# A change to a kernel

A Trainium2 kernel in raw Bass. Each change is traced through the code before it is run; then its result is given, and at the end why.

## The inputs

From the reference program:

~~~python
D_MODEL = 2048
BATCH = 1
SEQ = 256
DEPTH = 1
MLSTM_HEADS = 8
MLSTM_QK_DIM = D_MODEL // 16
MLSTM_V_DIM = D_MODEL // 8
MLSTM_QK_WIDTH = MLSTM_HEADS * MLSTM_QK_DIM
MLSTM_WIDTH = MLSTM_HEADS * MLSTM_V_DIM
CHUNK = 128
CONV_WIDTH = D_MODEL
CONV_K = 3
D_FF = ((8 * D_MODEL // 3 + 255) // 256) * 256
EPS = 1e-6
IN_SIZES = (MLSTM_QK_WIDTH, MLSTM_QK_WIDTH, MLSTM_WIDTH, MLSTM_WIDTH,
            MLSTM_HEADS, MLSTM_HEADS,
            CONV_WIDTH, CONV_WIDTH, CONV_WIDTH,
            D_MODEL, D_MODEL)
IN_WIDTH = sum(IN_SIZES)
kernel_name = "hybrid_mlstm_shortconv_gated_block"
_drawn_inputs = setup_inputs
def setup_inputs(seed: int = 0) -> dict:
    key = jax.random.key(seed)
    ks = jax.random.split(key, 16)
    f32 = jnp.float32
    nrm = lambda k, shape, scale: (jax.random.normal(k, shape, f32) * scale).astype(f32)
    x = jax.random.normal(ks[0], (BATCH, SEQ, D_MODEL), f32)
    norm_mix = 1.0 + nrm(ks[1], (DEPTH, D_MODEL), 0.02)
    w_in = nrm(ks[2], (DEPTH, D_MODEL, IN_WIDTH), D_MODEL ** -0.5)
    b_igate = nrm(ks[3], (DEPTH, MLSTM_HEADS), 0.1)
    b_fgate = (jnp.linspace(3.0, 6.0, MLSTM_HEADS, dtype=f32)[None, :]
               + nrm(ks[4], (DEPTH, MLSTM_HEADS), 0.1))
    conv_w = nrm(ks[5], (DEPTH, CONV_K, CONV_WIDTH), CONV_K ** -0.5)
    mh_norm = 1.0 + nrm(ks[6], (DEPTH, MLSTM_WIDTH), 0.02)
    w_branch_a = nrm(ks[7], (DEPTH, MLSTM_WIDTH, D_MODEL), MLSTM_WIDTH ** -0.5)
    w_branch_b = nrm(ks[8], (DEPTH, CONV_WIDTH, D_MODEL), CONV_WIDTH ** -0.5)
    w_out = nrm(ks[9], (DEPTH, D_MODEL, D_MODEL), D_MODEL ** -0.5)
    norm_ffn = 1.0 + nrm(ks[10], (DEPTH, D_MODEL), 0.02)
    w_gate = nrm(ks[11], (DEPTH, D_MODEL, D_FF), D_MODEL ** -0.5)
    w_up = nrm(ks[12], (DEPTH, D_MODEL, D_FF), D_MODEL ** -0.5)
    w_down = nrm(ks[13], (DEPTH, D_FF, D_MODEL), D_FF ** -0.5)
    norm_final = 1.0 + nrm(ks[14], (D_MODEL,), 0.02)
    return {"x": x, "norm_mix": norm_mix, "w_in": w_in, "b_igate": b_igate, "b_fgate": b_fgate,
            "conv_w": conv_w, "mh_norm": mh_norm, "w_branch_a": w_branch_a,
            "w_branch_b": w_branch_b, "w_out": w_out, "norm_ffn": norm_ffn,
            "w_gate": w_gate, "w_up": w_up, "w_down": w_down, "norm_final": norm_final}
def setup_inputs(seed=0):
    import zlib
    import numpy as np
    out = dict(_drawn_inputs(seed))
    spreads = {}
    factors = {'b_igate': 64.0, 'mh_norm': 8.0, 'norm_ffn': 4.4, 'norm_final': 7.775}
    for name, (base, spread) in spreads.items():
        noise = np.random.default_rng([zlib.crc32(name.encode()), seed]).standard_normal(out[name].shape)
        drawn = base * np.exp(spread * noise) if base else spread * noise
        out[name] = __import__('jax').numpy.asarray(drawn.astype(out[name].dtype))
    for name, factor in factors.items():
        out[name] = (out[name] * factor).astype(out[name].dtype)
    return out
~~~

## The kernel

This version passes the check below. Parts that the changes do not touch are left out, as marked.

~~~python
from contextlib import ExitStack
import numpy as np
import concourse.bass as bass
from concourse import mybir
ALU = mybir.AluOpType
ACT = mybir.ActivationFunctionType
AX = mybir.AxisListType
F32 = mybir.dt.float32
F32R = mybir.dt.float32r
P = 128
COLS = 512
RAW_SLOTS = 4
SPLIT_SLOTS = 2
KB = 4
MASKED = -1e30
STEPS = "ssSsSsSs"
# ... lines 17 to 23 stand in the diff
    main, other = (0, 4) if odd else (4, 0)
    names = ("P2", "Q5", "Q3", "Q4")
    others = ("P1", "P6", "P7", "FREE")
    return {n: main + k for k, n in enumerate(names)} | {n: other + k for k, n in enumerate(others)}
def starts(turn):
    return isinstance(turn, int) and turn == 0
class Chunk:
    def __init__(self, at, turn=0, stride=0):
        self.at, self.turn, self.stride = at, turn, stride
    def count(self, more):
        return self.at + more + self.turn * self.stride
    def landed(self, other=0):
        return 16 * ((self.at - other) // RAW_SLOTS + 1) + self.turn * (16 * self.stride // RAW_SLOTS)
    def next(self):
# ... lines 38 to 44 left out
def hybrid_block(nc, x, norm_mix, w_in, b_igate, b_fgate, conv_w, mh_norm, w_branch_a, w_branch_b,
                 w_out, norm_ffn, w_gate, w_up, w_down, norm_final, out):
    _, SEQ, D = x.shape
    H = b_igate.shape[1]
    DK, DV = D // 16, D // 8
    CHUNK = 128
    RT = SEQ // P
    KC = D // P
    F = w_gate.shape[2]
    FC = F // P
    NB = D // COLS
    FB = F // COLS
# ... lines 57 to 63 left out
    C_CC, C_CX = C_CB + D, C_CB + 2 * D
    C_GA, C_GB = C_CB + 3 * D, C_CB + 4 * D
# ... lines 66 to 72 left out
    G_FFN = G_OUT + NB * BC
    G_DOWN = G_FFN + 2 * FB * BC
    G_END = G_DOWN + FC
# ... lines 76 to 88 left out
    with ExitStack() as ctx:
        BASE = -(-nc.sbuf_base // 64) * 64
        CH = KB * COLS * 4
        AT = KC * SEQ * 4
        RING = BASE
        R1 = RING + (RAW_SLOTS + 2 * SPLIT_SLOTS) * CH
        R2 = R1 + 2 * AT
        R3 = R2 + 2 * AT
        Z = R3 + 2 * AT
        def at(name, shape, dt, offset):
            return nc.alloc_sbuf_tensor_at(name, shape, dt, offset=offset)
# ... lines 100 to 102 left out
        xT_hi, xT_lo = at("xT_hi", [P, KC, SEQ], F32R, R1), at("xT_lo", [P, KC, SEQ], F32R, R1 + AT)
        cuT_hi, cuT_lo = at("cuT_hi", [P, KC, SEQ], F32R, R2), at("cuT_lo", [P, KC, SEQ], F32R, R2 + AT)
        hmT_hi, hmT_lo = at("hmT_hi", [P, KC, SEQ], F32R, R3), at("hmT_lo", [P, KC, SEQ], F32R, R3 + AT)
        xn = at("xn", [P, RT, D], F32, R2)
# ... lines 107 to 115 left out
        actT = at("actT", [P, FC, SEQ], F32, Z)
        x1 = at("x1", [P, RT, D], F32, R2 + AT)
        FORMS = 22
        HALF_CH = 3 * COLS * 4
        s = R1
# ... lines 121 to 127 left out
        c_gate, c_up = at("c_gate", [P, RT, COLS], F32, s), at("c_up", [P, RT, COLS], F32, s + 4096)
# ... lines 129 to 132 left out
        vx = at("vx", [P, RT, H, DV + 1], F32, Z)
        sq_x = at("sq_x", [P, D], F32, Z)
        vec_rows = at("vec_rows", [96, P], F32, Z + 8192)
        wg_raw = at("wg_raw", [P, KC, 2 * H], F32, Z + 8192 + 512)
        s = Z + VX
# ... lines 138 to 154 left out
        s += 9216
        inter = at("inter", [P, DV + 1], F32, s)
        num = at("num", [P, DV + 1], F32, s + 1056)
        mT_hi, mT_lo = at("mT_hi", [P, KC, SEQ], F32R, Z), at("mT_lo", [P, KC, SEQ], F32R, Z + AT)
        gate = at("gate", [P, RT, COLS], F32, Z + 2 * AT)
        prod = at("prod", [P, RT, COLS], F32, Z + 2 * AT + 4096)
        merged = at("merged", [P, RT, COLS], F32, Z + 2 * AT + 8192)
        f_raw[1] = at("f_raw1", [P, KB, SEQ], F32, Z + 2 * AT + 8192)
        f_raw[3] = at("f_raw3", [P, KB, SEQ], F32, Z + 2 * AT)
        form_raw1 = at("form_raw1", [P, 12, P], F32, Z)
        a_hi, a_lo = at("a_hi", [P, 2, 2, SEQ], F32R, R3), at("a_lo", [P, 2, 2, SEQ], F32R, R3 + AT)
        ND = len(DOWN_S)
        down_form_hi = at("down_form_hi", [P, 4 * ND, P], F32R, R3 + 4096)
# ... lines 168 to 176 stand in the diff
        ident = at("ident", [P, P], F32, s)
        causal = at("causal", [P, P], F32, s + 512)
        vecT = at("vecT", [P, 96], F32, s + 1024)
        ones = at("ones", [64, P], F32R, s + 1408)
        cols = at("cols", [P, 6, H], F32, s + 1920)
        head_cols = at("head_cols", [P, 2, 6], F32, s + 2112)
        gate_bias = at("gate_bias", [H, 2], F32, s + 2176)
        half = at("half", [P, 2 * H], F32, s + 2208)
        ss = at("ss", [P, 2 * H], F32, s + 2272)
        rstd = at("rstd", [P, 2 * H], F32, s + 2336)
        ss1 = at("ss1", [P, RT, NB], F32, s + 2400)
        ssx = at("ssx", [P, 2, RT], F32, s + 2432)
        r_x = at("r_x", [P, 2, RT], F32, s + 2464)
# ... lines 190 to 196 left out
        ps = ctx.enter_context(nc.psum_tensor("ps", [P, 8, COLS], F32))
# ... lines 198 to 202 left out
        hi_used, lo_used = sem("hi_used"), sem("lo_used")
# ... lines 204 to 228 left out
        act_turned, act_out_of = sem("act_turned"), sem("act_out_of")
# ... lines 230 to 234 left out
        p1_out, u_step, bank_done, c_step = sem("p1_out"), sem("u_step"), sem("bank_done"), sem("c_step")
# ... lines 236 to 239 left out
        extra_out, main_out = sem("extra_out"), sem("main_out")
        down_done, y_sum, y_squared, y_total = sem("down_done"), sem("y_sum"), sem("y_squared"), sem("y_total")
        eps_set, y_rstd, y_gained = sem("eps_set"), sem("y_rstd"), sem("y_gained")
# ... lines 243 to 250 left out
        FIRST_S = STEPS.index("S")
        FORM_AT = (0, 10, 22)
        F_BLOCKS = NB - 1
        DN = FC // 2
        D_LAST = DOWN_S[-1]
        EXTRA_STEPS, MAIN_STEPS = 8, 4
        def down_chunk(c):
            return Chunk(G_DOWN + c)
        def is_down_s(c):
            return c < 2 * DN and c % DN in DOWN_S
        def down_turns(c):
            return S_TURNS * FB + c // DN * ND + DOWN_S.index(c % DN)
        def s_chunk_before(c):
            if c == DOWN_S[0]:
                return Chunk(G_FFN + LAST_S, FB - 1, 2 * BC)
            d = DOWN_S.index(c % DN)
            return down_chunk(c // DN * DN + DOWN_S[d - 1] if d else DN * (c // DN - 1) + D_LAST)
# ... lines 268 to 271 left out
        def _(sp):
            def load(chunk, source):
                if not (isinstance(chunk.turn, int) and chunk.count(0) < RAW_SLOTS):
                    sp.wait_ge(lo_split, chunk.count(1 - RAW_SLOTS))
# ... lines 276 to 278 left out
                sp.dma_start(dst, source).then_inc(raw_landed[chunk.raw], 16)
# ... lines 280 to 283 left out
            def load_x(g):
                sp.dma_start(xn[:, :, g * COLS:(g + 1) * COLS],
                             x_rows[:, :, g * COLS:(g + 1) * COLS]).then_inc(x_landed[g], 16)
            sp.dma_start(vec_rows[V_MIX:V_MIX + KC, :], kp(norm_mix)).then_inc(small_landed[0], 16)
            load_x(0)
            sp.dma_start(vec_rows[V_MH:V_MH + KC, :], kp(mh_norm)).then_inc(small_landed[0], 16)
            sp.dma_start(vec_rows[V_FN:V_FN + KC, :], kp(norm_ffn)).then_inc(small_landed[0], 16)
            sp.dma_start(vec_rows[V_TAP:V_TAP + TAPS * KC, :],
                         conv_w.rearrange("o j (k p) -> (o j k) p", p=P)).then_inc(small_landed[0], 16)
            for q in range(BC):
                if q == 0:
                    for b in range(2):
                        part = w_raw[:, 0, b * CH // 8:(b + 1) * CH // 8]
                        sp.dma_start(part.rearrange("p (k n) -> p k n", k=KB // 2),
# ... lines 298 to 303 left out
            sp.dma_start(wg_raw[:], w_in_k[:, :, C_GATES:C_GATES + 2 * H]).then_inc(small_landed[1], 16)
            sp.dma_start(gate_bias[:, 0:1], b_igate.rearrange("o h -> h o")).then_inc(small_landed[2], 16)
            sp.dma_start(gate_bias[:, 1:2], b_fgate.rearrange("o h -> h o")).then_inc(small_landed[2], 16)
# ... lines 307 to 309 left out
            with sp.Fori(0, 4) as i:
                load_block(G_V, i, BC, w_in_k, C_V + i * COLS)
            with sp.Fori(0, NB) as i:
                for n, c in enumerate((C_CB, C_CC, C_CX)):
                    load_block(G_CONV + n * BC, i, 3 * BC, w_in_k, c + i * COLS)
            with sp.Fori(0, NB) as i:
                load_block(G_O, i, BC, w_in_k, C_O + i * COLS)
            with sp.Fori(1, NB + 1) as i:
# ... lines 318 to 321 left out
            sp.wait_ge(lo_used, G_OUT)
            sp.dma_start(x1[:], x_rows).then_inc(x_again, 16)
            for q in range(1, BC):
                load(Chunk(G_OUT + BC + q), w_out_k[:, q * KB:(q + 1) * KB, COLS:2 * COLS])
            with sp.Fori(2, NB) as i:
# ... lines 327 to 329 left out
            def load_pair(i):
                for j in range(2 * BC):
                    c = Chunk(G_FFN + j, i, 2 * BC)
                    sp.wait_ge(lo_split, c.count(1 - RAW_SLOTS))
                    for u, w in ((1, w_gate_k), (0, w_up_k)):
                        sp.dma_start(raw_units[:, c.raw, :, u, :],
                                     halves(w)[:, :, PAIR_OF[j], bass.ds(i * COLS, COLS)]).then_inc(
                                         pair_landed[c.raw], 16)
            def load_down(c):
                k, col = c % DN * 2, c // DN * 2 * COLS
                chunk = down_chunk(c)
                sp.wait_ge(lo_split, chunk.count(1 - RAW_SLOTS))
                sp.dma_start(w_raw[:, chunk.raw, :].rearrange("p (k n) -> p k n", k=2),
                             w_down_k[:, k:k + 2, col:col + 2 * COLS]).then_inc(raw_landed[chunk.raw], 16)
            with sp.Fori(0, FB) as i:
# ... lines 345 to 352 stand in the diff
            for r in range(RT):
                for n in range(NB // 2):
                    c = (NB // 2 + n) * COLS
                    if r == 0:
                        sp.wait_ge(y_left, n + 1)
                        sp.dma_start(out_rows[:, r, n * COLS:(n + 1) * COLS],
                                     y[:, r, n * COLS:(n + 1) * COLS]).then_inc(stored[0], 16)
                    sp.wait_ge(y_right, r * (NB // 2) + n + 1)
                    sp.dma_start(out_rows[:, r, c:c + COLS], y[:, r, c:c + COLS]).then_inc(stored[r], 16)
            sp.wait_ge(stored[0], 16 * NB)
            sp.wait_ge(stored[1], 16 * NB // 2)
            sp.wait_ge(stored_left, 16)
        @block.gpsimd
        def _(pool):
# ... lines 367 to 379 left out
            def rstd_of(mean, source, total, result, squared, width, done):
                nc.gpsimd.tensor_scalar(out=total, in0=source, scalar1=1.0 / width, scalar2=EPS,
                                        op0=ALU.mult, op1=ALU.add).then_inc(mean, 1)
                pool.wait_ge(mean, squared)
                nc.gpsimd.tensor_tensor(out=result, in0=total, in1=half[:, 0:result.shape[1]],
                                        op=ALU.pow).then_inc(done, 1)
            pool.wait_ge(setup, 4)
            for r in range(RT):
                pool.wait_ge(x_squared, r + 1)
                rstd_of(x_mean, ssx[:, 0, r:r + 1], ssx[:, 1, r:r + 1], r_x[:, 0, r:r + 1], r + 1, D, x_rstd)
# ... lines 390 to 409 left out
            rstd_of(x1_mean, sums[:], sums[:], r_x[:, 1, :], 1, D, x1_rstd)
            def down_forms(d):
                k = 2 * DOWN_S[d]
                raw = down_form_raw[:, d % 2]
                if d == 0:
                    pool.wait_ge(lo_used, G_DOWN)
                    pool.wait_ge(act_out_of, 2 * FB - 2)
                if d >= 2:
                    pool.wait_ge(down_form_lo_done, d - 1)
                nc.gpsimd.tensor_tensor(out=raw[:, 0:2, :], in0=actT[:, k, :].rearrange("p (a t) -> p a t", a=2),
                                        in1=actT[:, k:k + 2, P:2 * P], op=ALU.subtract).then_inc(down_form_step, 1)
                pool.wait_ge(down_form_step, 3 * d + 1)
                nc.gpsimd.tensor_tensor(out=raw[:, 2, :], in0=raw[:, 1, :], in1=actT[:, k, 0:P],
                                        op=ALU.subtract).then_inc(down_form_step, 1)
                pool.wait_ge(down_form_step, 3 * d + 2)
                nc.gpsimd.tensor_tensor(out=raw[:, 3, :], in0=raw[:, 2, :], in1=actT[:, k + 1, 0:P],
                                        op=ALU.add).then_inc(down_form_step, 1)
# ... lines 427 to 433 left out
        def _(act):
            copy = lambda o, i, **kw: nc.scalar.activation(o, i, ACT.Copy, **kw)
            def split(chunk, landed=None):
                if landed is None:
                    act.wait_ge(raw_landed[chunk.raw], chunk.landed(2 * FB * BC if chunk.at >= G_DOWN else 0))
# ... lines 439 to 444 left out
            def take(chunk, pair, dst, func=ACT.Copy):
                act.wait_ge(lo_used, chunk.count(1))
# ... lines 447 to 520 left out
            def v_turn(i):
                for n in range(2):
# ... lines 523 to 530 left out
                    act.wait_ge(lo_used, c.count(1))
# ... lines 532 to 644 left out
            def pair_split(j, i):
# ... lines 646 to 651 left out
                if not (starts(i) and j == FIRST_S):
                    last = max(k for k in range(-2 * BC, j) if STEPS[k] == "S")
                    act.wait_ge(lo_used, Chunk(G_FFN + last, i, 2 * BC).count(1))
# ... lines 655 to 672 left out
            for n in range(NB):
# ... lines 674 to 686 left out
                for r in range(RT):
                    if n + r > 0:
                        act.wait_ge(x1_squared, n * RT + r)
                    nc.scalar.activation(prod[:, 0, :], x1[:, r, n * COLS:(n + 1) * COLS], ACT.Square,
                                         accum_out=ss1[:, r, n:n + 1]).then_inc(x1_squared, 1)
            def act_taken(d, h, bank):
                act.wait_ge(act_turned, d * 2 + h + 1)
                copy(actT[:, bass.ds(d * KB + h * 2, 2), :],
                     ps[:, bank, :].rearrange("p (k t) -> p k t", k=2)).then_inc(act_out_of, 1)
            def silu(i, r):
                act.wait_ge(c_step, (1, 5)[r] + i * 5)
                nc.scalar.activation(c_gate[:, r, :], c_gate[:, r, :], ACT.Silu,
                                     scale=r_x[:, 1, r:r + 1]).then_inc(silu_done, 1)
            def ffn_turn(i, odd, last=False):
                first = starts(i)
                banks = pair_banks(odd)
                for j in range(2 * BC):
                    if j == LAST_S + 1:
                        act.wait_ge(lo_used, Chunk(G_FFN + LAST_S, i, 2 * BC).count(1))
# ... lines 706 to 709 left out
                        copy(c_gate[:, 0, :], ps[:, banks["P1"], :]).then_inc(p1_out, 1)
                    if j < 2 * BC - 1:
                        pair_split(j + 1, i)
                    elif last:
                        split(Chunk(G_DOWN))
# ... lines 715 to 726 left out
            def stage(c):
                if c >= 2:
                    act.wait_ge(lo_used, down_chunk(c).count(-1))
                k = c % DN * 2
                copy(a_hi[:, c % 2], actT[:, k:k + 2, :]).then_inc(a_hi_staged, 1)
            def down_split(c):
                chunk = down_chunk(c)
                if is_down_s(c):
                    turns = down_turns(c)
                    if c < DN:
                        d = DOWN_S.index(c)
                        act.wait_ge(down_form_step, 3 * (d + 1))
                        copy(down_form_hi[:, 4 * d:4 * d + 4, :], down_form_raw[:, d % 2]).then_inc(
                            down_form_hi_done, 1)
                    act.wait_ge(t_step, turns * T_STEPS + T_STEPS)
                    act.wait_ge(lo_used, s_chunk_before(c).count(1))
                    copy(t_hi[:], t_raw[:].rearrange("p u n -> p (u n)")).then_inc(t_hi_done, 1)
                split(chunk)
                stage(c)
            def squares(r, n, at_sum):
                act.wait_ge(y_sum, at_sum)
                nc.scalar.activation(sq_y[:, n % 2], x1[:, r, n * COLS:(n + 1) * COLS], ACT.Square,
                                     scale=float(D) ** -0.5, accum_out=ss_y[:, r, n:n + 1]).then_inc(y_squared, 1)
            def scaled(r, n):
                part = y[:, r, n * COLS:(n + 1) * COLS]
                copy(part, part, scale=r_x[:, 0, r:r + 1]).then_inc(y_left, 1)
            ffn_turn(0, False)
            with act.Fori(0, FB // 2 - 1) as i:
                ffn_turn(i * 2 + 1, True)
                ffn_turn(i * 2 + 2, False)
            ffn_turn(FB - 2, True)
# ... lines 758 to 770 stand in the diff
                if c == 2:
                    for h in range(2):
                        act_taken(FB - 1, h, DOWN_BANKS[0][("P7", "Q5")[h]])
                if g == 1 and s in (10, 11):
                    r = s - 10
                    if r == 0:
                        act.wait_ge(lo_used, down_chunk(c).count(0))
                    for n in range(2):
                        if r > 0:
                            act.wait_ge(y_squared, n + 1)
                        squares(r, n, MAIN_STEPS)
            for r in range(RT):
                for n in (1, 0):
                    if r == 1 and n == 0:
                        act.wait_ge(y_rstd, 1)
                        act.wait_ge(y_gained, 1)
# ... lines 787 to 791 left out
            act.wait_ge(y_gained, 2)
# ... lines 793 to 797 left out
        def _(dve):
            V = nc.vector
            def split(chunk):
                dve.wait_ge(hi_split, chunk.count(1))
                if not (isinstance(chunk.turn, int) and chunk.count(0) < SPLIT_SLOTS):
                    dve.wait_ge(lo_used, chunk.count(1 - SPLIT_SLOTS))
                V.tensor_tensor(w_lo[:, chunk.split, :], w_raw[:, chunk.raw, :],
                                w_hi[:, chunk.split, :].bitcast(F32), ALU.subtract).then_inc(lo_split, 1)
            bank_kt = lambda b0: ps[:, b0:b0 + 2, :].rearrange("p b (k t) -> p (b k) t", k=2)
            def group_lo(n, steps, dst, hi, k0, scale_at=None):
                src = bank_kt(4)
                if scale_at is None:
                    dve.wait_ge(grp_hi, steps + 1)
                    V.tensor_tensor(dst[:, bass.ds(k0, KB), :], src, hi[:, bass.ds(k0, KB), :].bitcast(F32),
                                    ALU.subtract).then_inc(grp_lo, 1)
                    return
                for k in range(KB):
# ... lines 815 to 817 left out
                    last = V.scalar_tensor_tensor(out=dst[:, k0 + k, :], in0=src[:, k, :], scalar=vecT[:, c:c + 1],
                                                  in1=hi[:, k0 + k, :].bitcast(F32), op0=ALU.mult, op1=ALU.subtract)
                last.then_inc(grp_lo, 1)
            def x_low(g):
                for k in range(KB):
# ... lines 823 to 825 left out
                    V.scalar_tensor_tensor(
                        out=xT_lo[:, c, :], in0=bank_kt(4 + 2 * (g % 2))[:, k, :],
                        scalar=vecT[:, V_MIX + c:V_MIX + c + 1], in1=xT_hi[:, c, :].bitcast(F32),
                        op0=ALU.mult, op1=ALU.subtract).then_inc(x_lo_done, 1)
            x_low(0)
            split(Chunk(G_QK))
            for q in range(BC):
# ... lines 833 to 835 left out
                if q == 3:
                    dve.wait_ge(x_rstd, RT)
                    dve.wait_ge(setup, 3)
                    for r in range(RT):
                        V.tensor_scalar(out=diag[:, r, :], in0=ident[:], scalar1=r_x[:, 0, r:r + 1], scalar2=None,
                                        op0=ALU.mult).then_inc(diag_done, 1)
                    dve.wait_ge(gw_hi, 1)
                    part = lambda c: wg[:, :, c:c + 64].rearrange("p k (g c) -> p k g c", g=2)[:, :, :, 0:H]
                    V.tensor_tensor(part(64), wg_raw[:].rearrange("p k (g c) -> p k g c", g=2), part(0).bitcast(F32),
                                    ALU.subtract).then_inc(gw_lo, 1)
# ... lines 846 to 851 left out
            def gate_rows_1():
# ... lines 853 to 856 left out
                for n, (at_row, r) in enumerate(((0, r_a), (32, r_lf), (64, r_t), (96, r_b))):
                    V.tensor_tensor(flat_row(r), ps[at_row:at_row + H, 6, 0:SEQ], r_row[at_row:at_row + H, :],
                                    ALU.mult).then_inc(rows_dve, 1)
                dve.wait_ge(rows_dve, 5)
                V.scalar_tensor_tensor(out=r_a[:], in0=r_a[:], scalar=gate_bias[:, 0:1], in1=r_t[:], op0=ALU.add,
                                       op1=ALU.add).then_inc(rows_dve, 1)
                step(V.scalar_tensor_tensor(out=r_lf[:], in0=r_lf[:], scalar=gate_bias[:, 1:2], in1=r_b[:],
                                            op0=ALU.add, op1=ALU.add), 7)
                V.scalar_tensor_tensor(out=r_t[:], in0=r_lf[:], scalar=-1.0, in1=r_lf[:], op0=ALU.mult,
                                       op1=ALU.min).then_inc(rows_dve, 1)
            def gate_rows_2():
# ... lines 868 to 870 left out
                step(V.scalar_tensor_tensor(out=r_lf[:], in0=r_lf[:], scalar=0.0, in1=r_t[:], op0=ALU.min,
                                            op1=ALU.subtract), 9)
                V.tensor_tensor_scan(r_b[:, 0, :], row_ones, r_lf[:, 0, :], 0.0, ALU.mult,
                                     ALU.add).then_inc(rows_dve, 1)
                step(V.tensor_tensor_scan(r_b[:, 1, :], row_ones, r_lf[:, 1, :], 0.0, ALU.mult, ALU.add), 11)
                step(V.tensor_tensor(r_a[:], r_a[:], r_b[:], ALU.subtract), 12)
                step(V.tensor_tensor_scan(r_M[:, 0, :], row_ones, r_a[:, 0, :], 0.0, ALU.mult, ALU.max), 13)
                step(V.tensor_tensor(r_bM[:, 0, :], r_M[:, 0, :], r_b[:, 0, :], ALU.add), 14)
                step(V.tensor_tensor_scan(r_M[:, 1, :], row_ones, r_a[:, 1, :], r_bM[:, 0, P - 1:P], ALU.mult,
                                          ALU.max), 15)
                V.tensor_tensor(r_bM[:, 1, :], r_M[:, 1, :], r_b[:, 1, :], ALU.add).then_inc(rows_dve, 1)
                V.tensor_scalar(out=r_negM[:], in0=r_M[:], scalar1=-1.0, scalar2=None,
                                op0=ALU.mult).then_inc(rows_dve, 1)
            for q in range(BC):
# ... lines 885 to 890 left out
                if q == 3:
                    dve.wait_ge(neg_hi, 1)
                    V.tensor_tensor(neg[32:32 + H, :, :], r_negM[:], neg[0:H, :, :].bitcast(F32),
                                    ALU.subtract).then_inc(neg_lo, 1)
                    V.tensor_tensor(pick[:], ident[0:64, 0:H], ident[0:64, 32:32 + H], ALU.add).then_inc(neg_lo, 1)
# ... lines 896 to 900 left out
            def tap(d, j):
                for k in range(KB):
                    last = V.scalar_tensor_tensor(
                        out=uT[:, k, :], in0=pT[:, k, PAD + j:PAD + j + SEQ],
                        scalar=vecT[:, bass.ds(V_TAP + j * KC + k + d * KB, 1)], in1=uT[:, k, :],
                        op0=ALU.mult, op1=ALU.add)
                last.then_inc(tap_step, 1)
            def conv_low(d):
                dve.wait_ge(cu_hi, d + 1)
                V.tensor_tensor(cuT_lo[:, bass.ds(d * KB, KB), :], uT[:],
                                cuT_hi[:, bass.ds(d * KB, KB), :].bitcast(F32), ALU.subtract).then_inc(cu_lo, 1)
# ... lines 912 to 914 left out
            def conv_1(d):
# ... lines 916 to 919 left out
                V.tensor_tensor(uT[:], uT[:], cbT[:], ALU.mult).then_inc(u_done, 1)
            def conv_turn(i):
                first = starts(i)
                def normalise(b, source, emc, dst, steps, done):
# ... lines 924 to 927 left out
                    V.scalar_tensor_tensor(out=den[:, 1:2], in0=d, scalar=-1.0, in1=den[:, 0:1], op0=ALU.mult,
# ... lines 929 to 932 left out
                    V.tensor_scalar(out=dst, in0=source[:, 0:DV], scalar1=den[:, 2:3], scalar2=None,
                                    op0=ALU.mult).then_inc(done, 1)
# ... lines 935 to 939 left out
                def h_second(b):
                    dve.wait_ge(inter_out, i * 2 + b + 1)
                    V.tensor_tensor(num[:], ps[:, 6, 0:DV + 1], inter[:], ALU.add).then_inc(den_step, 1)
# ... lines 943 to 945 left out
                for j in range(3 * BC):
# ... lines 947 to 950 left out
                    if j == 1:
# ... lines 952 to 956 left out
                        for b in range(2):
                            V.tensor_scalar(out=sel[b][:], in0=neg[:].bitcast(F32),
                                            scalar1=pick[:, bass.ds(i * 2 + b, 1)],
                                            scalar2=None, op0=ALU.mult).then_inc(selected, 1)
# ... lines 961 to 964 left out
                    if j == 3:
                        for b in range(2):
                            dve.wait_ge(scored, i * 2 + b + 1)
                            V.tensor_tensor(head_w[:, b, :, :], ps[:, 6 + b, 2 * P:4 * P].rearrange("p (r t) -> p r t", r=RT),
                                            causal[:].rearrange("p (o t) -> p o t", o=1).to_broadcast([P, RT, P]),
                                            ALU.add).then_inc(weighed, 1)
                        for b in range(2):
# ... lines 972 to 974 left out
                            V.tensor_tensor(head_sc[:, b, :, :], ps[:, 6 + b, 0:2 * P].rearrange("p (r t) -> p r t", r=RT),
                                            head_w[:, b, :, :], ALU.mult).then_inc(scores_done, 1)
                    if j == 4:
                        for b in range(2):
                            dve.wait_ge(staged, i * 2 + b + 1)
                            V.tensor_scalar(out=head_kw[:, b, :], in0=head_qk[:, b, 2, :],
                                            scalar1=head_cols[:, b, WK:WK + 1], scalar2=None,
                                            op0=ALU.mult).then_inc(kw_done, 1)
# ... lines 983 to 990 left out
                dve.wait_ge(lo_used, c.count(1))
                dve.wait_ge(act_out, A_CONV + 2 + i * 2)
                for r in range(RT):
                    last = V.scalar_tensor_tensor(out=nat[:, r, :], in0=ps[:, 4 + r, :], scalar=r_x[:, 0, r:r + 1],
                                                  in1=nat[:, r, :], op0=ALU.mult, op1=ALU.mult)
# ... lines 996 to 999 left out
            for n in range(NB):
# ... lines 1001 to 1012 left out
                for r in range(RT):
                    for b in range(2):
                        h = 2 * n + b
                        last = V.scalar_tensor_tensor(out=hm[:, r, b * DV:(b + 1) * DV], in0=vx[:, r, h, 0:DV],
                                                      scalar=rstd[:, r * H + h:r * H + h + 1],
                                                      in1=nat[:, r, b * DV:(b + 1) * DV], op0=ALU.mult, op1=ALU.mult)
                last.then_inc(hm_done, 1)
            def merge_turn(i):
                first = starts(i)
                for j in range(4 * BC):
# ... lines 1023 to 1029 left out
                    if j == 3 + BC:
                        dve.wait_ge(lo_used, c.count(1))
                        dve.wait_ge(act_out, A_MERGE + 1 + i * 2)
                        V.tensor_tensor(prod[:], ps[:, 2:4, :], gate[:], ALU.mult).then_inc(dve_out, 1)
                dve.wait_ge(lo_used, c.count(1))
# ... lines 1035 to 1037 left out
                V.tensor_tensor(merged[:], ps[:, 2:4, :], gate[:], ALU.mult).then_inc(dve_out, 1)
                dve.wait_ge(dve_out, V_MERGE + 2 + i * 2)
                V.tensor_tensor(merged[:], merged[:], prod[:], ALU.add).then_inc(m_done, 1)
# ... lines 1041 to 1043 left out
            def pair_split(j, i):
# ... lines 1045 to 1052 left out
                V.tensor_tensor(t_lo[:], t_raw[:].rearrange("p u n -> p (u n)"), t_hi[:].bitcast(F32),
                                ALU.subtract).then_inc(t_lo_done, 1)
# ... lines 1055 to 1063 left out
            def down_sums(c):
                chunk = down_chunk(c)
                dve.wait_ge(raw_landed[chunk.raw], chunk.landed(2 * FB * BC))
                dve.wait_ge(t_lo_done, down_turns(c))
                sums_of(chunk, down_turns(c))
            def sums_of(c, before):
                raw = raw_units[:, c.raw]
                V.tensor_tensor(t_raw[:, 0:2, :], raw[:, 0:1, :].to_broadcast([P, 2, COLS]), raw[:, 1:3, :],
                                ALU.add).then_inc(t_step, 1)
                dve.wait_ge(t_step, before * T_STEPS + 1)
                V.tensor_tensor(raw[:, 0, :], t_raw[:, 0, :], raw[:, 2, :], ALU.add).then_inc(t_step, 1)
                dve.wait_ge(t_step, before * T_STEPS + 2)
                V.tensor_tensor(t_raw[:, 2, :], raw[:, 0, :], raw[:, 3, :], ALU.add).then_inc(t_step, 1)
            def f_low(b, done, halves=1, at_half=0):
                for h in (range(at_half, at_half + 1) if halves > 1 else (0,)):
                    dve.wait_ge(f_hi_done, done + h)
                    ks = slice(h * KB // halves, (h + 1) * KB // halves)
                    kf = slice(b * KB + ks.start, b * KB + ks.stop)
                    V.tensor_tensor(fT_lo[:, kf, :], f_raw[b][:, ks, :], fT_hi[:, kf, :].bitcast(F32),
                                    ALU.subtract).then_inc(f_lo_done, 1)
            def forms(g, raw, plain):
# ... lines 1085 to 1090 left out
                if sums:
                    V.tensor_tensor(s1, a[:, at_s, low], b[:, at_s, low], ALU.subtract).then_inc(form_step, 1)
                V.tensor_tensor(raw[:, 0:KB, :], a[:, :, top], a[:, :, low], ALU.subtract).then_inc(form_step, 1)
                if sums:
                    dve.wait_ge(form_step, FORM_STEPS[g] + 1)
                    V.tensor_tensor(s2, s1, a[:, at_s, top], ALU.subtract).then_inc(form_step, 1)
                V.tensor_tensor(raw[:, KB:KB + plain, :], b[:, at_p, top], b[:, at_p, low],
                                ALU.subtract).then_inc(form_step, 1)
                if sums:
                    dve.wait_ge(form_step, FORM_STEPS[g] + 3)
                    V.tensor_tensor(s4, s2, b[:, at_s, top], ALU.add).then_inc(form_step, 1)
            def forms_low(g, raw, at_form, count):
                dve.wait_ge(form_hi_done, g + 1)
                V.tensor_tensor(form_lo[:, at_form:at_form + count, :], raw[:],
                                form_hi[:, at_form:at_form + count, :].bitcast(F32),
                                ALU.subtract).then_inc(form_lo_done, 1)
            for n in range(NB):
# ... lines 1108 to 1123 left out
                dve.wait_ge(lo_used, c.count(1))
                if n == 0:
                    dve.wait_ge(x_again, 16)
                part = x1[:, :, n * COLS:(n + 1) * COLS]
                V.tensor_tensor(part, ps[:, 2 * (n % 2):2 * (n % 2) + 2, :], part, ALU.add).then_inc(dve_out, 1)
            def swiglu(i):
                for r in range(RT):
                    dve.wait_ge(c_step, (4, 5)[r] + i * 5)
                    dve.wait_ge(silu_done, i * 2 + r + 1)
                    done = V.scalar_tensor_tensor(out=c_up[:, r, :], in0=c_up[:, r, :], scalar=r_x[:, 1, r:r + 1],
                                                  in1=c_gate[:, r, :], op0=ALU.mult, op1=ALU.mult)
                done.then_inc(dve_out, 1)
            def ffn_turn(i, odd, last=False):
                first = starts(i)
                banks = pair_banks(odd)
                for j in range(2 * BC):
                    if j == LAST_S + 1:
                        dve.wait_ge(p1_out, i + 1)
                        if first:
                            dve.wait_ge(x1_rstd, 1)
                        if not first:
                            dve.wait_ge(act_turned, i * 2)
                        V.tensor_tensor(c_up[:, 0, :], ps[:, banks["P6"], :], c_gate[:, 0, :],
                                        ALU.add).then_inc(u_step, 1)
                        dve.wait_ge(u_step, i * 2 + 1)
                        V.tensor_tensor(c_gate[:, 1, :], ps[:, banks["P7"], :], c_up[:, 0, :],
                                        ALU.add).then_inc(u_step, 1)
# ... lines 1151 to 1159 left out
                    elif last:
                        stage(0)
                        split(Chunk(G_DOWN))
# ... lines 1163 to 1165 left out
                    if first and j == 0:
                        dve.wait_ge(x1_squared, RT * NB)
                        V.tensor_reduce(sums[:], ss1[:], axis=AX.X, op=ALU.add).then_inc(x1_summed, 1)
# ... lines 1169 to 1172 left out
                def add(n, out, name, in1, op):
                    if n < 4:
                        dve.wait_ge(bank_done, i * 3 + n)
                    else:
                        dve.wait_ge(lo_used, Chunk(G_FFN + 2 * BC - 1, i, 2 * BC).count(1))
                    V.tensor_tensor(out, ps[:, banks[name], :], in1, op).then_inc(c_step, 1)
                add(1, c_gate[:, 0, :], "P2", c_gate[:, 0, :], ALU.add)
                dve.wait_ge(u_step, i * 2 + 2)
                add(2, c_up[:, 0, :], "Q5", c_up[:, 0, :], ALU.subtract)
                add(2, c_up[:, 1, :], "Q5", c_gate[:, 1, :], ALU.subtract)
                dve.wait_ge(c_step, i * 5 + 2)
                add(3, c_up[:, 0, :], "Q3", c_up[:, 0, :], ALU.add)
                add(4, c_gate[:, 1, :], "Q4", c_gate[:, 1, :], ALU.add)
            def stage(c):
                dve.wait_ge(a_hi_staged, c + 1)
                if c >= 2:
                    dve.wait_ge(lo_used, down_chunk(c).count(-1))
                k = c % DN * 2
                V.tensor_tensor(a_lo[:, c % 2], actT[:, k:k + 2, :], a_hi[:, c % 2].bitcast(F32),
                                ALU.subtract).then_inc(a_lo_staged, 1)
            def down_split(c):
                stage(c)
                if is_down_s(c):
                    if c < DN:
                        d = DOWN_S.index(c)
                        dve.wait_ge(down_form_hi_done, d + 1)
                        V.tensor_tensor(down_form_lo[:, 4 * d:4 * d + 4, :], down_form_raw[:, d % 2],
                                        down_form_hi[:, 4 * d:4 * d + 4, :].bitcast(F32),
                                        ALU.subtract).then_inc(down_form_lo_done, 1)
                    dve.wait_ge(t_hi_done, down_turns(c) + 1)
                    V.tensor_tensor(t_lo[:], t_raw[:].rearrange("p u n -> p (u n)"), t_hi[:].bitcast(F32),
# ... lines 1204 to 1232 stand in the diff
                                ALU.add).then_inc(y_sum, 1)
            MAIN = ((0, "P2"), (0, "Q3"), (1, "Q4"), (1, "E"))
            ffn_turn(0, False)
            with dve.Fori(0, FB // 2 - 1) as i:
                ffn_turn(i * 2 + 1, True)
                ffn_turn(i * 2 + 2, False)
            ffn_turn(FB - 2, True)
            ffn_turn(FB - 1, False, last=True)
            for c in range(2 * DN):
                g, s = c // DN, c % DN
                if is_down_s(c + 2):
                    down_sums(c + 2)
                if c + 1 < 2 * DN:
# ... lines 1246 to 1264 stand in the diff
                                       op1=ALU.mult).then_inc(y_right, 1)
            dve.wait_ge(extra_out, 2 * EXTRA_STEPS)
            dve.wait_ge(eps_set, 1)
            for k, (r, name) in enumerate(MAIN):
                dve.wait_ge(down_done, k + 1)
                take_main(1, r, name)
                if k == 1:
                    dve.wait_ge(y_squared, 6)
                    V.tensor_reduce(sums[:, 0:1], ss_y[:, 0, :], axis=AX.X, op=ALU.add).then_inc(y_total, 1)
            dve.wait_ge(y_rstd, 1)
            dve.wait_ge(y_sum, MAIN_STEPS + 2)
            gained(0, NB // 2)
            dve.wait_ge(y_squared, 8)
            V.tensor_reduce(sums[:, 1:2], ss_y[:, 1, :], axis=AX.X, op=ALU.add).then_inc(y_total, 1)
# ... lines 1279 to 1284 left out
        def _(pe):
            T = nc.tensor
            def project(chunk, banks, hi, lo, q, midway=None):
# ... lines 1288 to 1308 left out
                last.then_inc(lo_used, 1)
            def turn_block(source, bank, done, each_bank=False):
                for k in range(KB):
                    for r in range(RT):
                        at_col = (k % 2) * SEQ + r * P
                        last = T.transpose(ps[:, bank + k // 2, at_col:at_col + P],
                                           source[:, r, k * P:(k + 1) * P], ident[:])
                    if k == KB - 1 or (each_bank and k == 1):
                        last.then_inc(done, 1)
# ... lines 1318 to 1472 left out
            for n in range(NB):
# ... lines 1474 to 1477 left out
                for q in range(BC):
# ... lines 1479 to 1485 left out
                    if n > 0 and q == 0:
# ... lines 1487 to 1491 left out
                        turn_block(x1[:, :, (n - 1) * COLS:n * COLS], 4, f_turned)
            def turn_half(source, h, bank, done):
                for k in range(2):
                    for r in range(RT):
                        last = T.transpose(ps[:, bank, k * SEQ + r * P:k * SEQ + (r + 1) * P],
                                           source[:, r, (2 * h + k) * P:(2 * h + k + 1) * P], ident[:])
                last.then_inc(done, 1)
            def turn_act(d, h, bank):
# ... lines 1500 to 1502 left out
                turn_half(c_up, h, bank, act_turned)
# ... lines 1504 to 1515 left out
            SUMS = (("P1", "A11", 1), ("P6", "S2", 0), ("P7", "D1", 5), ("P2", "A12", 3), ("Q5", "S1", 4),
                    ("Q3", "S4", 2), ("Q4", "A22", 6))
            PLAIN = (("P2", "A11", 1), ("P2", "A12", 3), ("Q5", "A21", 0), ("Q5", "A22", 2),
                     ("Q3", "D1", 0), ("Q3", "D2", 2), ("Q4", "A21", 1), ("Q4", "A22", 3))
            def pair_step(j, i, odd):
# ... lines 1521 to 1524 left out
                extra = ("P1", "P6", "P7")
# ... lines 1526 to 1542 left out
                if j == 2 * BC - 1:
                    pe.wait_ge(lo_split, c.count(1))
                    for name in dict.fromkeys(p[0] for p in parts):
# ... lines 1546 to 1551 left out
                        last.then_inc(lo_used if name == "Q4" else bank_done, 1)
# ... lines 1553 to 1559 left out
                last.then_inc(lo_used, 1)
            def ffn_turn(i, odd):
                first = starts(i)
                free = pair_banks(odd)["FREE"]
                for j in range(2 * BC):
# ... lines 1565 to 1578 left out
                    if first and j in (0, 1):
                        pe.wait_ge(dve_out, V_FFN)
                        pe.wait_ge(f_raw_done, F_BLOCKS + j)
                        turn_half(x1[:, :, (NB - 1) * COLS:NB * COLS], j, free, f_turned)
# ... lines 1583 to 1585 left out
            with pe.Fori(0, FB // 2) as i:
                ffn_turn(i * 2 + 1, True)
                ffn_turn(i * 2 + 2, False)
            DOWN_SUMS = (("P1", "A11", 1), ("P6", "S2", 0), ("P7", "D1", 5), ("P2", "A12", 3), ("Q5", "S1", 4),
# ... lines 1590 to 1592 left out
            EXTRA = ("P1", "P6", "P7", "Q5")
            def down_operands(c):
                chunk = down_chunk(c)
                banks = DOWN_BANKS[c // DN]
                def tile(part, name):
# ... lines 1598 to 1600 left out
                    n = 4 * DOWN_S.index(c % DN) + ("D1", "S1", "S2", "S4").index(name)
# ... lines 1602 to 1614 left out
            def down(c):
                g, s = c // DN, c % DN
                chunk = down_chunk(c)
# ... lines 1618 to 1621 left out
                if is_down_s(c):
                    pe.wait_ge(down_form_lo_done, DOWN_S.index(s) + 1)
                    pe.wait_ge(t_hi_done, down_turns(c) + 1)
                begun = set()
                for part in parts:
                    name = part[0]
                    last = high(part, start=name not in begun and s == (DOWN_S[0] if name in EXTRA else 0))
                    begun.add(name)
                last.then_inc(hi_used, 1)
                pe.wait_ge(lo_split, chunk.count(1))
                for n, part in enumerate(parts):
                    name = part[0]
                    ends = s == (D_LAST if name in EXTRA else DN - 1)
                    last = low(part, ends and name not in [p[0] for p in parts[n + 1:]])
                last.then_inc(lo_used, 1)
            for c in range(2 * DN - 2):
                if c == 0:
                    pe.wait_ge(u_step, 2 * FB)
                    pe.wait_ge(act_out_of, 2 * FB - 2)
                if c == DOWN_S[0]:
                    pe.wait_ge(act_out_of, 2 * FB)
                if c == DN:
                    pe.wait_ge(extra_out, 5)
                if c == DN + DOWN_S[0]:
                    pe.wait_ge(y_sum, MAIN_STEPS)
                down(c)
                if c == 1:
                    pe.wait_ge(dve_out, V_FFN + FB)
                    for h in range(2):
                        turn_half(c_up, h, DOWN_BANKS[0][("P7", "Q5")[h]], act_turned)
            for r in range(RT):
                own = DOWN_PLAIN[4 * r:4 * r + 4]
                for c in (2 * DN - 2, 2 * DN - 1):
                    chunk = down_chunk(c)
                    high, low = down_operands(c)
                    if r == 0:
                        pe.wait_ge(hi_split, chunk.count(1))
                        pe.wait_ge(a_lo_staged, c + 1)
                    if c < 2 * DN - 1:
# ... lines 1661 to 1689 left out
~~~

## The check

Each version is built for the chip and then run in the instruction-level simulator with its race detector on. The run must end, and the outputs must be finite and agree with the reference within bounds. A version can fail by a data race, a semaphore race, a deadlock, NaN or inf, wrong values, a read of memory that it has not written, or a refusal by the build. The simulator fills memory that was never written with NaN and refuses most reads of bytes that still belong to an earlier tile.

## Change 1, to the kernel above

~~~diff
--- before.py
+++ after.py
@@ -17,7 +17,7 @@
 PAIR_OF = (0, 2, 3, 1, 4, 6, 5, 7)
 LAST_S = 6
 PLAIN_OF = (3, 2)
-DOWN_S = (4, 7, 10, 13, 16, 18)
+DOWN_S = (3, 6, 9, 12, 15, 18)
 DOWN_BANKS = [{n: at + k for at, names in ((4 * g, ("P2", "Q3", "Q4", "E")), (4 - 4 * g, ("P1", "P6", "P7", "Q5")))
                for k, n in enumerate(names)} for g in range(2)]
 def pair_banks(odd):
@@ -168,9 +168,9 @@
         down_form_lo = at("down_form_lo", [P, 4 * ND, P], F32R, R3 + AT + 4096)
         down_form_raw = at("down_form_raw", [P, 2, 4, P], F32, R1)
         assert 4 * ND * P * 4 <= AT - 4096
-        y = at("y", [P, RT, D], F32, Z)
-        sq_y = at("sq_y", [P, 2, COLS], F32, Z + 2 * D * 4)
-        g_final = at("g_final", [P, D], F32, Z + 3 * D * 4)
+        g_final = at("g_final", [P, D], F32, Z)
+        y = at("y", [P, RT, D], F32, Z + D * 4)
+        sq_y = at("sq_y", [P, 2, COLS], F32, R1)
         CONST = Z + 2 * AT + 12288
         assert s + 2 * 1056 <= CONST, (s, CONST)
         s = CONST
@@ -345,8 +345,8 @@
                 load_pair(i)
             for c in range(2 * DN):
                 load_down(c)
-                if c == 2 * DN - 2:
-                    sp.wait_ge(lo_used, G_DOWN + DN + 16)
+                if c == DN + 9:
+                    sp.wait_ge(lo_used, G_DOWN + DN + 4)
                     sp.dma_start(g_final[:],
                                  norm_final.rearrange("(a n) -> a n", a=1).to_broadcast([P, D])).then_inc(
                                      final_landed, 16)
@@ -758,13 +758,13 @@
             ffn_turn(FB - 1, False, last=True)
             for c in range(2 * DN):
                 g, s = c // DN, c % DN
+                if c + 1 < 2 * DN:
+                    down_split(c + 1)
                 if s == D_LAST + 1:
                     act.wait_ge(lo_used, down_chunk(c).count(0))
                     if g > 0:
                         act.wait_ge(extra_out, g * EXTRA_STEPS)
                     copy(c_gate[:, 0, :], ps[:, DOWN_BANKS[g]["P1"], :]).then_inc(p1_out, 1)
-                if c + 1 < 2 * DN:
-                    down_split(c + 1)
                 if c == 0:
                     for r in range(RT):
                         silu(FB - 1, r)
@@ -1204,29 +1204,32 @@
                                     ALU.subtract).then_inc(t_lo_done, 1)
                 split(down_chunk(c))
             block_of = lambda t, r, n: t[:, r, n * COLS:(n + 1) * COLS]
-            def take_extra(g):
+            def take_extra(g, part):
                 banks = DOWN_BANKS[g]
                 first, second = 2 * g, 2 * g + 1
                 done = g * EXTRA_STEPS
                 bank = lambda name: ps[:, banks[name], :]
-                dve.wait_ge(lo_used, down_chunk(g * DN + D_LAST).count(1))
-                dve.wait_ge(act_turned, 2 * FB)
-                for r in range(RT):
-                    V.tensor_tensor(block_of(x1, r, first), bank("Q5"), block_of(x1, r, first),
+                if part == 0:
+                    dve.wait_ge(lo_used, down_chunk(g * DN + D_LAST).count(1))
+                    dve.wait_ge(act_turned, 2 * FB)
+                    for r in range(RT):
+                        V.tensor_tensor(block_of(x1, r, first), bank("Q5"), block_of(x1, r, first),
+                                        ALU.add).then_inc(extra_out, 1)
+                    V.tensor_tensor(block_of(x1, 0, second), bank("P1"), block_of(x1, 0, second),
                                     ALU.add).then_inc(extra_out, 1)
-                V.tensor_tensor(block_of(x1, 0, second), bank("P1"), block_of(x1, 0, second),
-                                ALU.add).then_inc(extra_out, 1)
-                dve.wait_ge(p1_out, FB + g + 1)
-                V.tensor_tensor(c_up[:, 0, :], bank("P6"), c_gate[:, 0, :], ALU.add).then_inc(extra_out, 1)
-                dve.wait_ge(extra_out, done + 4)
-                V.tensor_tensor(c_gate[:, 1, :], bank("P7"), c_up[:, 0, :], ALU.add).then_inc(extra_out, 1)
-                V.tensor_tensor(block_of(x1, 0, first), block_of(x1, 0, first), c_up[:, 0, :],
-                                ALU.subtract).then_inc(extra_out, 1)
-                dve.wait_ge(extra_out, done + 5)
-                V.tensor_tensor(block_of(x1, 1, first), block_of(x1, 1, first), c_gate[:, 1, :],
-                                ALU.subtract).then_inc(extra_out, 1)
-                V.tensor_tensor(block_of(x1, 1, second), block_of(x1, 1, second), c_gate[:, 1, :],
-                                ALU.add).then_inc(extra_out, 1)
+                elif part == 1:
+                    dve.wait_ge(p1_out, FB + g + 1)
+                    V.tensor_tensor(c_up[:, 0, :], bank("P6"), c_gate[:, 0, :], ALU.add).then_inc(extra_out, 1)
+                    dve.wait_ge(extra_out, done + 4)
+                    V.tensor_tensor(c_gate[:, 1, :], bank("P7"), c_up[:, 0, :], ALU.add).then_inc(extra_out, 1)
+                else:
+                    V.tensor_tensor(block_of(x1, 0, first), block_of(x1, 0, first), c_up[:, 0, :],
+                                    ALU.subtract).then_inc(extra_out, 1)
+                    dve.wait_ge(extra_out, done + 5)
+                    V.tensor_tensor(block_of(x1, 1, first), block_of(x1, 1, first), c_gate[:, 1, :],
+                                    ALU.subtract).then_inc(extra_out, 1)
+                    V.tensor_tensor(block_of(x1, 1, second), block_of(x1, 1, second), c_gate[:, 1, :],
+                                    ALU.add).then_inc(extra_out, 1)
             def take_main(g, r, name):
                 n = 2 * g + (name in ("P2", "Q4"))
                 V.tensor_tensor(block_of(x1, r, n), ps[:, DOWN_BANKS[g][name], :], block_of(x1, r, n),
@@ -1246,19 +1249,19 @@
                     down_split(c + 1)
                 if c == 0:
                     swiglu(FB - 1)
-                if s == D_LAST + 1:
-                    take_extra(g)
+                if D_LAST < s <= D_LAST + 3:
+                    take_extra(g, s - D_LAST - 1)
                 if c == DN:
                     dve.wait_ge(lo_used, down_chunk(c).count(0))
                     dve.wait_ge(extra_out, EXTRA_STEPS)
                     for r, name in MAIN:
                         take_main(0, r, name)
-                if c == 2 * DN - 2:
+                if g == 1 and s in (14, 17):
+                    r = (14, 17).index(s)
                     dve.wait_ge(final_landed, 16)
                     dve.wait_ge(y_sum, MAIN_STEPS)
-                    for r in range(RT):
-                        V.tensor_tensor(y[:, r, 0:2 * COLS], x1[:, r, 0:2 * COLS], g_final[:, 0:2 * COLS],
-                                        ALU.mult).then_inc(y_gained, 1)
+                    V.tensor_tensor(y[:, r, 0:2 * COLS], x1[:, r, 0:2 * COLS], g_final[:, 0:2 * COLS],
+                                    ALU.mult).then_inc(y_gained, 1)
             def gained(r, n):
                 V.scalar_tensor_tensor(out=block_of(y, r, n), in0=block_of(x1, r, n), scalar=r_x[:, 0, r:r + 1],
                                        in1=g_final[:, n * COLS:(n + 1) * COLS], op0=ALU.mult,
~~~

### Trace

1. Hunks in order.
- H1: `DOWN_S` becomes (3, 6, 9, 12, 15, 18); `D_LAST` stays 18, `ND` stays 6.
- H2: `g_final` to Z, `y` to Z+8192, `sq_y` to R1.
- H3: the `g_final` DMA issues at c = DN+9, behind `lo_used >= G_DOWN+DN+4`.
- H4: on ScalarE `down_split(c + 1)` moves ahead of the P1 copy into `c_gate[:, 0]`.
- H5: `take_extra` splits into three parts; `extra_out` still totals 8 per group.
- H6: the parts run at s = 19, 20, 21; the `y` products move to g = 1, s = 14 and 17 (`y_gained`).

2. Sizes. D_FF = 5632, FC = 44, DN = 22, FB = 11. `actT` at Z holds 1024 bytes per k. Chunk c reads k = 2s, 2s+1, bytes Z+2048s to Z+2048(s+1), in `stage` on both ScalarE and VectorE. Below, `lo_used` is counted relative to G_DOWN: value n means chunks 0..n-1 are finished. TensorE finishes chunk c only after `lo_split` of c, which VectorE issues after its `stage(c)`.

3. H1, the last actT blocks. Block 10 (k = 40..43) is written by `act_taken(FB - 1, ...)` at c = 2, through banks P7 and Q5 of group 0. TensorE waits at `c == DOWN_S[0]`, now 3: `pe.wait_ge(act_out_of, 2 * FB)`. Does that wait close a cycle? ScalarE at c = 2 first runs `down_split(3)`, then `act_taken`. Chunk 3 is now a sum chunk, so `down_split(3)` waits on:
- `down_form_step >= 3`: GpSimd `down_forms(0)` needs `lo_used >= G_DOWN` and `act_out_of >= 20`, both before block 10. It reads k = 6, 7, long written.
- `t_step`: VectorE runs `down_sums(3)` at c = 1. Before it stands `swiglu(10)` at c = 0, needing `silu_done`, which ScalarE gives at its c = 0. `down_sums(3)` needs chunk 3 landed; its load needs `lo_split` count(-3) = 0 relative, met.
- `s_chunk_before(3)`: the last FFN sum chunk, finished.
- `stage(3)`: `lo_used >= 2`, given by `down(1)`.
Then `act_taken` needs `act_turned` 21, 22. TensorE turns right after `down(1)`, behind `dve_out >= V_FFN + FB` from `swiglu`. None of these needs `down(3)`. The slot wait inside ScalarE's `split(3)` is in lines left out. No cycle among the printed waits.

4. H1, GpSimd forms. The last form uses k = 36, 37, under `act_out_of >= 20` covering k < 40; unchanged at d = 5. `t_raw` reuse: `down_sums(c)` waits `t_lo_done >= down_turns(c)`, and spacing is now a uniform 3, against gaps of 3 and 2 before. `down_sums(6)` at VectorE c = 4 follows `down_split(3)` at c = 2, so its wait is satisfiable.

5. H1, group 1 extra banks. `DOWN_BANKS[1]` puts main in 4..7 and extra in 0..3; group 0 is the reverse. TensorE at c = 25 waits `y_sum >= 4`, given at VectorE c = 22 after `down_split(23)`, needing `lo_used >= 22`. Chunks 22..24 are plain and do not need it. Banks 0..3 are free before the first extra write.

6. H2/H3, `g_final` over actT k = 0..7, that is s = 0..3, chunks 22..25 in group 1. The DMA waits `lo_used >= 26`: chunk 25 finished, so both stages of it completed (VectorE `stage` waits `a_hi_staged`, and the later `lo_split` increments on completion in VectorE's FIFO queue). GpSimd's read of k = 6, 7 is covered through `down_form_hi_done`, chunk 3. SP issues `load_down(31)` first, needing `lo_split >= 28`; the following wait on 26 does not depend on later loads. The overwrite lands after the last reader.

7. H2/H6, `y` at Z+8192. Row 0 columns 0:1024 are bytes Z+8192..12288, k = 8..11, s = 4, 5, chunks 26, 27. Row 1 begins at Z+16384; columns 0:1024 cover k = 16..19, s = 8, 9, chunks 30, 31. The row 0 write is at c = 36, after `down_split(37)` whose `stage` waits `lo_used >= 36`. That covers every read of chunks 26, 27. Row 1 at c = 39 has `lo_used >= 39`, past chunk 31. The right halves (k = 12..15, 20..23, s up to 11) are written at the tail. `y` ends at Z+24576, inside actT. `final_landed` is waited before both products. `x1` columns 0:1024 are final after `take_main(0)`, waited by `y_sum >= 4`. `y_gained` still reaches 1 for row 0 and 2 for row 1, matching ScalarE's waits.

8. H2, `sq_y` at R1, 4096 bytes, over `down_form_raw` ([2, 4, 128] fp32 = 4096 bytes). Last readers of the raw forms: ScalarE's copy and VectorE's low part for d = 4, 5 (chunks 15, 18). `squares` first runs at c = 32 behind `lo_used >= 32`; TensorE's `down(18)` waited `down_form_lo_done >= 6`. Group 1 builds no forms (`if c < DN`). Does `c_gate` sit at R1? `c_gate` is at `s`, advanced in lines left out; `down_form_raw` at R1 is written while the last `c_gate` sums and `silu(10)` are live in the passing code, which indicates separate bytes. `sq_y` is written and never read.

9. H4. At c = 19 ScalarE runs `down_split(20)`: `stage(20)` waits `lo_used >= 19`, the same value as the P1 copy. Plain chunk, no need of `p1_out`. For g = 1, c = 41, the copy waits `extra_out >= 8`, given at VectorE c = 21. `c_gate[:, 0]` was read by the fourth increment, covered.

10. H4/H5, bank P1 (bank 4 for g = 0) is read by ScalarE's copy and by VectorE's third add in part 0. Both wait on `lo_used >= 19`; the Trainium skill, "PSUM — Partial Sum Buffer", states that reads by two engines on one bank and quadrant collide. Is there an order? VectorE's P1 read precedes `wait_ge(p1_out)` in the old code too, and ScalarE's copy for g = 0 waits on no `extra_out`. In the old order the copy preceded `split(20)`, and VectorE's `split(20)` waits `hi_split` of chunk 20 before `take_extra`; so the copy was complete before VectorE's read, through ScalarE's in-order completion. In the new order `hi_split` for chunk 20 is incremented before the copy. VectorE at c = 19 runs `down_split(20)`, then part 0 with waits on `lo_used` and `act_turned` only. `a_hi_staged` 21 also precedes the copy. Nothing orders ScalarE's read of bank 4 against VectorE's reads: `bank("P1")` is the third instruction after VectorE's split, and the copy follows `stage(20)`. The two reads of bank 4 are unordered; the same holds for bank 0 at c = 41, where `extra_out >= 8` belongs to group 0.

11. H5, remaining. Part 2's first subtract reads `c_up[:, 0]` and `x1` block written by increments 1 and 4; part 1 waited `done + 4`. The last add follows `done + 5`. TensorE at c = 22 waits `extra_out >= 5`, given at VectorE c = 20 after `down_split(21)`, no cycle. The loop reaches s = 21 at c = 43, so 16 is reached for the tail wait. `is_down_s` guards c+2 ≥ 44.

12. Weighing. The aliasing moves, counts and deadlock checks close. The one ordering lost is step 10: ScalarE and VectorE reading one PSUM bank with no semaphore chain, on every schedule unordered, first at c = 19. The uncertainty is whether the detector counts read against read; the check lists PSUM bank conflicts. The forecast is a bank conflict reported as a data race.

Verdict before the run: it fails with a data race (chance of passing: 30 in 100).

### Result

The version failed with a data race.

~~~text
PsumBankConflict: PSUM bank conflict (core 0): DVE READ(ps) and the earlier Activation READ(ps) both use PSUM bank 4, partitions 0-31, and nothing orders them: the earlier instruction is Activation instruction #633 and engine DVE is only synchronized with Activation instructions through #632.
Prior Instruction I-2416 : ACT Activation wait:S[lo_used]>=283 out=[dt.float32@c_gate_75_set:[[1024, 128], [1, 512]]] in=[dt.float32@ps_set+2048:[[4096, 128], [1, 512]], 0, 1, 0] func=ActivationFunctionType.Copy  update:S[p1_out]++1
Current Instruction I-4251 : DVE TensorTensor out=[dt.float32@x1_68_set+512:[[4096, 128], [1, 512]]] in=[dt.float32@ps_set+2048:[[4096, 128], [1, 512]], dt.float32@x1_68_set+512:[[4096, 128], [1, 512]]] op=AluOpType.add  update:S[extra_out]++1
~~~

## Trying a fix

Step 10 found it. The message's ACT copy from `ps` bank 4, signalling `p1_out`, is `c_gate[:, 0, :]` from P1; the DVE add is part 0's third. ACT is known only through #632, and the copy is #633. `take_extra` needs its existing `p1_out` wait before that add. This covers both groups and keeps the new ScalarE order.

~~~diff
--- before.py
+++ after.py
@@ -1216,8 +1216,8 @@
                         V.tensor_tensor(block_of(x1, r, first), bank("Q5"), block_of(x1, r, first),
                                         ALU.add).then_inc(extra_out, 1)
+                    dve.wait_ge(p1_out, FB + g + 1)
                     V.tensor_tensor(block_of(x1, 0, second), bank("P1"), block_of(x1, 0, second),
                                     ALU.add).then_inc(extra_out, 1)
                 elif part == 1:
-                    dve.wait_ge(p1_out, FB + g + 1)
                     V.tensor_tensor(c_up[:, 0, :], bank("P6"), c_gate[:, 0, :], ALU.add).then_inc(extra_out, 1)
                     dve.wait_ge(extra_out, done + 4)
~~~

`p1_out` 12 and 13 now order the ScalarE copies before VectorE's P1 reads of banks 4 and 0; part 1 inherits the wait. The new risk is a deadlock, but VectorE finishes `down_split(c + 1)` first, and the second copy needs only `extra_out >= 8`, already reached in group 0. Counts stay unchanged. What remains is a hidden fault in the moved `g_final`, `y` or `sq_y`, whose printed readers look ordered. Chance of passing: 87 in 100.

The patched version passed the check.

The pass confirms that waiting for ScalarE's copy before part 0's P1 add removes the reported race; the patched version was not run on a chip. The patch is a cure for both groups and keeps all six hunks. It gives up any start of that add ahead of the copy. The forecast's "needs only `extra_out >= 8`" is false: the second copy also waits on `lo_used` at `down_chunk(c).count(0)`.

## Why change 1 failed

The rule comes from the Trainium skill, "PSUM — Partial Sum Buffer": two engines on one bank and quadrant collide, read against read included.

The passing kernel had both reads, protected only indirectly. ScalarE's copy preceded `down_split(c + 1)`, and VectorE waited on `a_hi_staged` and `hi_split`, raised by later ScalarE instructions, before its own read. H4 puts the copy behind the ScalarE instructions that raise them, so neither wait covers it any longer.

On a chip an overlap raises `PSUM_COLLISION` and corrupts the reads; whether the timing overlaps was not run.

The trace in hindsight. Step 10 decided it, naming the lost chain and the bank. One clause of step 12 is false: the check as printed lists a data race among its failures but does not name PSUM bank conflicts. The result settles step 12's doubt: the checker counts read against read. Step 3 left ScalarE's slot wait in `split` to left-out lines, and step 8 inferred the place of `c_gate` from the passing code; the patched version keeps those lines, which supports both in the simulator only. The second instance, bank 0 at c = 41, does not appear in the message; the patched version orders it by the same line.

To carry over. When instructions are reordered on one engine, list for each moved PSUM access the other engines' accesses to the same bank and quadrant, reads included. Check whether their order rested on a semaphore raised by an instruction that now comes earlier.
